# A change to a kernel

A Trainium2 kernel in Tile. Each change is traced through the code before it is run; then its result is given, and at the end why.

## The inputs

From the reference program:

~~~python
D_MODEL = 2048
BATCH = 1
SEQ = 256
DEPTH = 1
CHUNK = 64
SSD_HEAD_DIM = 64
SSD_INNER = D_MODEL
SSD_HEADS = SSD_INNER // SSD_HEAD_DIM
SSD_GROUPS = 8
SSD_HEADS_PER_GROUP = SSD_HEADS // SSD_GROUPS
SSD_STATE = 128
CONV_WIDTH = 4
XBC_DIM = SSD_INNER + 2 * SSD_GROUPS * SSD_STATE
S5_WIDTH = D_MODEL // 2
S5_GROUP_CH = 16
S5_GROUPS = S5_WIDTH // S5_GROUP_CH
S5_STATE = 64
N_EXPERT_GROUPS = 4
EXPERTS_PER_GROUP = 8
N_EXPERTS = N_EXPERT_GROUPS * EXPERTS_PER_GROUP
TOP_K_INNER = 2
EXPERT_FF = D_MODEL // 4
MOE_BLOCK = 128
IN_SIZES = (SSD_INNER, XBC_DIM, SSD_HEADS, S5_WIDTH, 2 * D_MODEL)
IN_DIM = sum(IN_SIZES)
IN_SPLITS = tuple(int(s) for s in np.cumsum(IN_SIZES)[:-1])
RMS_EPS = 1e-6
kernel_name = "hybrid_ssd_s5_hmoe_block"
~~~

The reference program's inputs, by name, type and shape:

~~~text
x: float32 [1, 256, 2048]
norm_mix_w: float32 [1, 2048]
w_in: float32 [1, 2048, 11296]
conv_w: float32 [1, 4, 4096]
conv_b: float32 [1, 4096]
dt_bias: float32 [1, 32]
a_log: float32 [1, 32]
d_ssd: float32 [1, 32]
norm_ssd_w: float32 [1, 2048]
w_a_up: float32 [1, 2048, 2048]
s5_lambda_re: float32 [1, 64, 64]
s5_lambda_im: float32 [1, 64, 64]
s5_log_dt: float32 [1, 64]
s5_b_re: float32 [1, 64, 64, 16]
s5_b_im: float32 [1, 64, 64, 16]
s5_c_re: float32 [1, 64, 16, 64]
s5_c_im: float32 [1, 64, 16, 64]
s5_d: float32 [1, 1024]
w_glu: float32 [1, 1024, 1024]
w_b_up: float32 [1, 1024, 2048]
gate_b: float32 [1, 4096]
w_out: float32 [1, 2048, 2048]
norm_ffn_w: float32 [1, 2048]
w_route_group: float32 [1, 2048, 4]
b_route_group: float32 [1, 4]
w_route_expert: float32 [1, 2048, 32]
b_route_expert: float32 [1, 32]
w_exp_gate: float32 [1, 32, 2048, 512]
w_exp_up: float32 [1, 32, 2048, 512]
w_exp_down: float32 [1, 32, 512, 2048]
norm_final_w: float32 [2048]
~~~

## The kernel

This version passes the check below. Parts that the changes do not touch are left out, as marked.

~~~python
import math
from collections import deque
import numpy as np
import concourse.bass as bass
import concourse.tile as tile
from concourse import mybir
F32 = mybir.dt.float32
F32R = mybir.dt.float32r
BF16 = mybir.dt.bfloat16
AF = mybir.ActivationFunctionType
ALU = mybir.AluOpType
PSUM = bass.MemoryType.PSUM
DRAM = bass.MemoryType.DRAM
P = 128
T = 256
DM = 2048
KT = DM // P
NH = 32
NG = 8
S5W = 1024
NGP = 32
IN_DIM = 11296
C_Z, C_X, C_B, C_C, C_DT, C_U, C_GA, C_GB = 0, 2048, 4096, 5120, 6144, 6176, 7200, 9248
MAGIC = 12582912.0
TWO_PI = 2.0 * math.pi
CW1 = 6.28125
CW2 = float(np.float32(TWO_PI - CW1) // np.float32(2.0 ** -21) * np.float32(2.0 ** -21))
CW3 = TWO_PI - CW1 - CW2
EPS = 1e-6
TWO_PI_DN = float(np.nextafter(np.float32(TWO_PI), np.float32(0)))
NE = 32
CONST_COLS = {}
def make_consts():
    parts, off = [], 0
    def add(name, a):
        nonlocal off
        a = np.asarray(a, np.float32)
        b = np.zeros((P, a.shape[1]), np.float32)
        b[: a.shape[0]] = a
        CONST_COLS[name] = (off, a.shape[1])
        off += a.shape[1]
        parts.append(b)
    p = np.arange(P)
    tri = (p[None, :] >= p[:, None])
    add("ident", np.eye(P))
    add("iota", np.broadcast_to(np.arange(64), (P, 64)))
    add("mask", np.concatenate([tri, np.ones((P, P)), tri], 1))
    add("below", p[:, None] < p[None, :])
    add("bmB", (p[:, None] // 64) == np.arange(2)[None])
    add("bmC", ((p[:, None] // 16) % 2) == np.arange(2)[None])
    add("e32", (np.arange(32)[:, None] % 2) == (p[None, :] // 64))
    add("stk", (p[:, None] % 32) == np.arange(32)[None])
    add("sel", (np.arange(32)[:, None] // 2) == np.arange(16)[None])
    return np.concatenate(parts, 1)
CONSTS = make_consts()
VEC = {}
def _vec_layout():
    o = 0
    for n, r in (("nmix", 16), ("convb", 32), ("nssd", 16), ("s5d", 8), ("gateb", 32), ("nffn", 16)):
        VEC[n] = o
        o += r
    return o
NV1 = _vec_layout()
def hybrid_block(tc, A, cst_d, out_d, dbg=None, upto="all", cap=64):
    nc = tc.nc
    V, S, PE, SP, G = nc.vector, nc.scalar, nc.tensor, nc.sync, nc.gpsimd
    dbg = dbg or {}
    opened = []
    def dump(name, ap, dst=None):
        if name in dbg:
            SP.dma_start(out=dbg[name] if dst is None else dst(dbg[name]), in_=ap)
    def pool(name, bufs=1, side="left", space=None):
        kw = {"reuse_waits": "tile"} if space is None else {"space": space}
        p = tc.tile_pool(name=name, bufs=bufs, side=side, **kw)
        opened.append(p)
        return p, p.__enter__()
    def close(p):
        opened.remove(p)
        p.__exit__(None, None, None)
    x_d = A["x"][0]
    w_in = A["w_in"][0]
    const_m, const = pool("const", side="right")
    wp_m, wp = pool("wp", side="left")
    ps_m, ps = pool("ps", side="left", space=PSUM)
    dr_m, dr = pool("dr", space=DRAM)
    def psA(shape, name):
        return ps.tile(shape, F32, tag="mm", name=name, bufs=2)
    def psB(shape, name, tag, bufs):
        return ps.tile(shape, F32, tag=tag, name=name, bufs=bufs)
    CA = P + 64
    cstA = const.tile([P, CA], F32, name="cstA")
    cstB = const.tile([P, CONSTS.shape[1] - CA], F32, name="cstB")
    cstC = const.tile([P, 480], F32, name="cstC")
    def C(name, rows=P):
        o, n = CONST_COLS[name]
        return cstA[:rows, o:o + n] if o < CA else cstB[:rows, o - CA:o - CA + n]
    ident = C("ident")
    iota = C("iota")
    UW = 4
    EARLY = 2.0
    SLACK = 5.0
    SLACK2 = 3.5
    EX1 = 11
    RAWB = 3
    WHB = 4
    WLB = 4
    WARM = 16
    DISC = 14.0
    HOLD = 1.5
    HOLD2 = 2.0
    HOLD3 = 2.0
    WARM0 = 18
    WARM1 = 8
    WARM2 = 14
    class Stream:
        def __init__(self):
            self.units = []
            self.raw = {}
            self.wh = {}
            self.split = {}
            self.nl = 0
            self.nh = 0
            self.ns = 0
        def load(self):
            if self.nl >= len(self.units):
                return
            u = self.units[self.nl]
            t = wp.tile([P, UW, 512], F32, name="raw", bufs=RAWB)
            src = u["w"][u["k0"] * P:(u["k0"] + UW) * P, u["c0"]:u["c0"] + 512].rearrange("(k p) n -> p k n", p=P)
            n = 2 if self.nl == 0 else UW
            for k in range(0, UW, n):
                SP.dma_start(out=t[:, k:k + n], in_=src[:, k:k + n])
            self.raw[self.nl] = t
            self.nl += 1
        def hi_next(self):
            i, h = divmod(self.nh, 2)
            if i >= len(self.units):
                return
            wh = wp.tile([P, 2, 512], F32R, name="wh", bufs=WHB)
            S.activation(wh, self.raw[i][:, 2 * h:2 * h + 2], AF.Copy)
            self.wh[self.nh] = wh
            self.nh += 1
        def lo_next(self, eng=None):
            i, h = divmod(self.ns, 2)
            if i >= len(self.units):
                return
            wl = wp.tile([P, 2, 512], F32R, name="wl", bufs=WLB)
            wh = self.wh.pop(self.ns)
            (eng or V).tensor_tensor(wl, self.raw[i][:, 2 * h:2 * h + 2], wh.bitcast(F32), op=ALU.subtract)
            self.split[self.ns] = (wh, wl)
            if h == 1:
                del self.raw[i]
            self.ns += 1
    st = Stream()
    def add_block(w, c0, kt, hi, lo, evac, mode="w", before=None):
        for k0 in range(0, kt, UW):
            st.units.append(dict(w=w, c0=c0, k0=k0, first=(k0 == 0), last=(k0 + UW == kt), hi=hi, lo=lo,
                                 evac=evac, mode=mode, before=before if k0 == 0 else None))
# ... lines 159 to 161 left out
        def __init__(self, *tiles):
            self.tiles = tiles
        def __getitem__(self, ix):
            return self.tiles[ix[1]][:, 0]
    def mm_half(hh):
        i, h = divmod(hh, 2)
        u = st.units[i]
        if u["first"] and h == 0:
            if u["mode"] == "w":
                accs[u["evac"]] = psA([P, 4, T], "acc")
            elif i < len(st.units) - 4:
                accs[u["evac"]] = psA([P, 2, 512], "acc")
            else:
                accs[u["evac"]] = Two(psA([P, 2, 512], "acc"), psB([P, 1, 512], "accb", "bu", 2))
        acc = accs[u["evac"]]
        wh, wl = st.split.pop(hh)
        if hh == 0:
            for n, (a, lo) in enumerate(((wh, False), (wl, False), (wh, True))):
                for k in range(2):
                    x = u["lo" if lo else "hi"](k)
                    for cb in range(4):
                        PE.matmul(acc[:, cb], a[:, k, cb * P:cb * P + P], x, start=n + k == 0 and cb % 2 == 0,
                                  stop=False, skip_group_check=True)
            return None
        for k2 in range(2):
            k = u["k0"] + 2 * h + k2
            hi, lo = u["hi"](k), u["lo"](k)
            fk = u["first"] and h == 0 and k2 == 0
            lk = u["last"] and h == 1 and k2 == 1
            if u["mode"] == "w":
                for cb in range(4):
                    cs = slice(cb * P, cb * P + P)
                    PE.matmul(acc[:, cb], wh[:, k2, cs], hi, start=fk and cb % 2 == 0, stop=False,
                              skip_group_check=True)
                    PE.matmul(acc[:, cb], wh[:, k2, cs], lo, start=False, stop=False,
                              skip_group_check=True)
                    PE.matmul(acc[:, cb], wl[:, k2, cs], hi, start=False, stop=lk,
                              skip_group_check=True)
            else:
                for tb in range(2):
                    ts = slice(tb * P, tb * P + P)
                    PE.matmul(acc[:, tb], hi[:, ts], wh[:, k2], start=fk, stop=False)
                    PE.matmul(acc[:, tb], lo[:, ts], wh[:, k2], start=False, stop=False)
                    PE.matmul(acc[:, tb], hi[:, ts], wl[:, k2], start=False, stop=lk)
        return acc if u["last"] and h == 1 else None
    hT_m, hTp = pool("hT", side="left")
    hTh = hTp.tile([P, KT, T], F32R, name="hTh")
    hTl = hTp.tile([P, KT, T], F32R, name="hTl")
# ... lines 210 to 212 left out
    xt = [init.tile([P, DM], F32, name=f"x{b}", tag=f"x{b}") for b in range(2)]
    rows = init.tile([P, 2, P], F32, name="rows")
    s5t = init.tile([NGP + 4, 16, P], F32, name="s5q")
    s5q, nfr = s5t[:NGP], s5t[NGP:NGP + 4, 0:4].rearrange("p a b -> p (a b)")
    s5s = init.tile([NGP, 4], F32, name="s5s")
    bn = init.tile([P, 2, NGP, 16], F32, name="bn")
    cn = init.tile([P, 2, 8, 64], F32, name="cn")
    wdt = init.tile([P, KT, NH], F32, name="wdt")
    dsk = const.tile([NH, 1], F32, name="dsk")
    drow = init.tile([P, 2, NH], F32, name="drow")
    for h in range(2):
        SP.dma_start(out=xt[0][:, 1024 * h:1024 * h + 1024], in_=x_d[0:P, 1024 * h:1024 * h + 1024])
    S.dma_start(out=s5s[:, 0:2], in_=A["s5_log_dt"][0].rearrange("(a b) -> a b", b=2))
    S.dma_start(out=s5q[:, 0], in_=A["s5_lambda_re"][0].rearrange("(a b) n -> a (b n)", b=2))
    S.dma_start(out=s5q[:, 1], in_=A["s5_lambda_im"][0].rearrange("(a b) n -> a (b n)", b=2))
    SP.dma_start(out=cstA, in_=cst_d[:, :CA])
    SP.dma_start(out=rows[VEC["nmix"]:VEC["nmix"] + 16, 0], in_=A["norm_mix_w"][0].rearrange("(r p) -> r p", p=P))
    for h in range(2):
# ... lines 231 to 235 left out
    def load_early():
        for n, src in (("convb", A["conv_b"]), ("nssd", A["norm_ssd_w"]),
                       ("s5d", A["s5_d"]), ("gateb", A["gate_b"])):
            r = src.shape[-1] // P
            SP.dma_start(out=rows[VEC[n]:VEC[n] + r, 0], in_=src[0].rearrange("(r p) -> r p", p=P))
        SP.dma_start(out=nfr, in_=A["norm_ffn_w"][0].rearrange("(q n) -> q n", n=512))
        SP.dma_start(out=rows[:, 1], in_=A["conv_w"][0].rearrange("k (r p) -> (k r) p", p=P))
    def load_rest():
        SP.dma_start(out=wdt, in_=w_in[:, C_DT:C_DT + NH].rearrange("(k p) n -> p k n", p=P))
        SP.dma_start(out=cstB, in_=cst_d[:, CA:])
        for j, (bs, cs) in enumerate((("s5_b_re", "s5_c_re"), ("s5_b_im", "s5_c_im"))):
            SP.dma_start(out=bn[:, j], in_=A[bs][0].rearrange("(a b) n c -> (b n) a c", b=2))
            SP.dma_start(out=cn[:, j], in_=A[cs][0].rearrange("(a b) c n -> (b c) a n", b=8))
    cols = const.tile([P, P], F32, name="cols")
    kcol = const.tile([P, 5], F32, name="kcol")
    for j, v in enumerate((EPS, math.pi / 2, -math.pi / 2, -0.5, -0.25)):
        V.memset(kcol[:, j:j + 1], v)
    k_eps, k_hpi, k_nhpi, k_nhalf, k_nquart = (kcol[:, j:j + 1] for j in range(5))
    ones, wcols = cstC[:, 0:P], cstC[:, P:2 * P]
    V.memset(ones, 1.0)
    def vcol(n, j):
        o = VEC[n] + j
        return cols[:, o:o + 1]
    def wcol(k, ct):
        return wcols[:, k * 32 + ct:k * 32 + ct + 1]
    hgb, dch, sd = cstC[:, 416:448], cstC[:, 448:464], cstC[:NH, 464:480]
    def prep_cols():
        pt = psB([P, 2, P], "ptc", "ssd", 2)
        nf = VEC["nffn"]
        PE.transpose(pt[:, 0, :nf], rows[:nf, 0], ident[:nf, :nf])
        for k in range(4):
            PE.transpose(pt[:, 0, nf + 4 * k:nf + 4 * k + 4], nfr[:, k::4], ident[NGP:NGP + 4, NGP:NGP + 4])
        PE.transpose(pt[:, 1], rows[:, 1], ident)
        V.tensor_copy(cols[:, 16:nf], pt[:, 0, 16:nf])
        V.tensor_copy(cols[:, nf:nf + 16].rearrange("p (q k) -> p k q", k=4),
                      pt[:, 0, nf:nf + 16].rearrange("p (k q) -> p k q", q=4))
        V.tensor_copy(wcols, pt[:, 1])
        V.tensor_scalar(hgb, cols[:, VEC["gateb"]:VEC["gateb"] + 32], 0.5, None, op0=ALU.mult)
    def prep_dch():
        V.tensor_scalar(sd, C("sel", NH), dsk, None, op0=ALU.mult)
        pt = psB([P, 16], "ptd", "ssd", 2)
        PE.matmul(pt, C("e32", NH), sd, start=True, stop=True)
        V.tensor_copy(dch, pt)
    uT = up.tile([P, 8, T], F32, name="uT")
    lB = s5.tile([P, 8, 2, P], F32, name="lB", tag="lB")
    lC = s5.tile([P, 2, 8, P], F32, name="lC", tag="lC")
    c_mag = s5.tile([P, NGP], F32, name="c_mag")
    tA = s5.tile([P, NGP, 16], F32, name="tA")
    tB = s5.tile([P, NGP, 16], F32, name="tB")
    S5 = {}
    def tt(o, a, b, op):
        V.tensor_tensor(o, a, b, op=op)
    def ts(o, a, s1, s2, op0, op1):
        V.tensor_scalar(o, a, s1, s2, op0=op0, op1=op1)
    def gt(o, a, b, op):
        G.tensor_tensor(o, a, b, op=op)
    def gs(o, a, s1, s2, op0, op1=ALU.bypass):
        G.tensor_scalar(o, a, s1, s2, op0=op0, op1=op1)
    def s5_disc():
# ... lines 295 to 302 left out
        MB = MAGIC / 32768.0
# ... lines 304 to 317 left out
        S.activation(sn, f, AF.Sin, scale=math.pi)
        S.activation(cs_, f, AF.Abs)
        S.activation(cs_, cs_, AF.Sin, scale=-math.pi, bias=k_hpi[:NGP])
# ... lines 321 to 340 left out
        yield 0.0
        pt = psB([P, 5, NGP], "pts", "bu", 2)
        for j, src in enumerate((mag, fh, fl, cr, ci)):
            PE.transpose(pt[:, j], src, ident[:NGP, :NGP])
        ccol = init.tile([P, 5, NGP], F32, name="ccol")
        yield 0.0
# ... lines 347 to 350 left out
    hT32 = init.tile([P, KT, T], F32, name="hT32", tag="hT32")
    ssq = const.tile([P, 4], F32, name="ssq")
    rr = const.tile([P, 2], F32, name="rr")
    def norm_first():
        dgt = init.tile([P, 2, P], F32, name="dg", tag="dg")
        dg = [dgt[:, b] for b in range(2)]
        junk = hT32[:, 8:16].rearrange("p a b -> p (a b)")
        S.activation(ssq[:, 0:1], kcol[:, 0:1], AF.Sqrt)
        warm = psB([P, P], "warm", "ssd", 2)
        for n in range(WARM0):
            PE.matmul(warm, ones, ones, start=(n == 0), stop=(n == WARM0 - 1))
        ptn = psB([P, 16], "ptn", "bu", 2)
        PE.transpose(ptn, rows[:16, 0], ident[:16, :16])
        sqp = init.tile([P, 2, 3], F32, name="sqp")
        def squares(b):
            x = xt[b]
            S.activation(junk[:, :1024], x[:, :1024], AF.Square, accum_out=sqp[:, b, 0:1])
            S.activation(junk[:, 1024:1536], x[:, 1024:1536], AF.Square, accum_out=sqp[:, b, 1:2])
            V.scalar_tensor_tensor(junk[:, 1536:], x[:, 1536:], 1.0, x[:, 1536:],
                                   op0=ALU.mult, op1=ALU.mult, accum_out=sqp[:, b, 2:3])
            V.tensor_reduce(ssq[:, b:b + 1], sqp[:, b], axis=mybir.AxisListType.X, op=ALU.add)
        def warm_up(n):
            warm = psB([P, P], "warm", "ssd", 2)
            for i in range(n):
                PE.matmul(warm, ones, ones, start=(i == 0), stop=(i == n - 1))
        def root(b):
            S.activation(rr[:, b:b + 1], ssq[:, b:b + 1], AF.Sqrt, scale=1.0 / DM, bias=k_eps)
            V.reciprocal(rr[:, b:b + 1], rr[:, b:b + 1])
            V.tensor_scalar(dg[b], ident, rr[:, b:b + 1], None, op0=ALU.mult)
        tags = deque((("bu", 2), ("ssd", 2)) * 4)
        lag = deque()
        def turn_pe(q, b):
            pt = psB([P, 4, P], "pth", *tags.popleft())
            for k in range(4):
                kk = q * 4 + k
                PE.matmul(pt[:, k], xt[b][:, kk * P:(kk + 1) * P], dg[b], start=(k == 0), stop=(k == 3),
                          skip_group_check=True)
            return pt
        def turn_out(q, b, pt):
            ks, ts_ = slice(q * 4, q * 4 + 4), slice(b * P, b * P + P)
            V.tensor_tensor(hT32[:, ks, ts_], pt,
                            cols[:, q * 4:q * 4 + 4, None].to_broadcast([P, 4, P]), op=ALU.mult)
            S.activation(hTh[:, ks, ts_], hT32[:, ks, ts_], AF.Copy)
            lag.append((ks, ts_))
        def turn(q, b):
            turn_out(q, b, turn_pe(q, b))
        def finish():
            ks, ts_ = lag.popleft()
            V.tensor_tensor(hTl[:, ks, ts_], hT32[:, ks, ts_], hTh[:, ks, ts_].bitcast(F32), op=ALU.subtract)
# ... lines 400 to 430 left out
    acs_d = dr.tile([NH, T], F32, name="acs_d")
    def prep_dt():
# ... lines 433 to 438 left out
        part = init.tile([P, T], F32, name="dtpart", tag="dg")
# ... lines 440 to 446 left out
        v = init.tile([P, 8, 2, NH], F32, name="dtv")
# ... lines 448 to 475 left out
        acsT = init.tile([NH, T], F32, name="acsT")
# ... lines 477 to 483 left out
    def prep_c():
        cx = init.tile([P, 2, 8, 2, 64], F32, name="cx", tag="x1")
# ... lines 486 to 497 left out
    def prep_s5():
        ccol = S5["ccol"]
        sc = init.tile([P, 6, NGP, 16], F32, name="sc", tag="hT32")
# ... lines 501 to 508 left out
        i16 = init.tile([P, 16], F32, name="i16")
# ... lines 510 to 517 left out
        bx = init.tile([P, 2, NGP, 2, 16], F32, name="bx", tag="x0")
# ... lines 519 to 535 left out
    def tab_gen():
        def phase(gp):
            d = s5.tile([P, 16, 16], F32, name="s5d", bufs=2)
            V.tensor_tensor(d, tA[:, gp, :, None].to_broadcast([P, 16, 16]),
                            tB[:, gp, None, :].to_broadcast([P, 16, 16]), op=ALU.add)
            return d.rearrange("p a b -> p (a b)")
        d = phase(0)
        yield 0.35
        for gp in range(NGP):
            while len(tabs) >= 2:
                yield None
            e = s5.tile([P, T], F32, name="s5e")
            tab = s5.tile([P, 2, T], F32, name="s5tab", bufs=2)
# ... lines 549 to 559 left out
    def rot_gen():
        def project(ct, jj):
            bus = {}
            for j in (2 * jj, 2 * jj + 1):
                bu = psB([P, 2, T], "bu", "bu", 2)
                bus[j] = bu
            for c in range(2):
                for j in (2 * jj, 2 * jj + 1):
                    rs = slice(32 * j, 32 * j + 32)
                    PE.matmul(bus[j][:, c], lB[rs, ct, c], uT[rs, ct], start=(c == 0), stop=(c == 1),
                              skip_group_check=True)
            return bus
        def outputs(ct, pr):
            sy = psB([P, T], "sy", "bu", 2)
            for n, (m, w) in enumerate(((0, 0), (2, 0), (1, 1), (3, 1))):
                for j in range(4):
                    PE.matmul(sy[32 * j:32 * j + 32], lC[:, w, ct, 32 * j:32 * j + 32], pr[j][:, m],
                              start=(n == 0), stop=(n == 3))
            return sy
        def close_ct(ct, sy):
            V.scalar_tensor_tensor(uT[:, ct], uT[:, ct], vcol("s5d", ct), sy, op0=ALU.mult, op1=ALU.add)
            queue("gelu", gelu_gen(ct))
# ... lines 582 to 584 left out
        for ct in range(8):
            pr = {}
            for j in range(4):
# ... lines 588 to 592 left out
                t1 = s5.tile([P, 2, T], F32, name="s5t1")
                t2 = s5.tile([P, 2, T], F32, name="s5t2")
# ... lines 595 to 606 left out
                qq = s5.tile([P, 2, T], F32, name="s5q2", tag="s5t2")
# ... lines 608 to 610 left out
                pp = s5.tile([P, 4, T], F32, name="s5p", tag="s5p", bufs=4)
# ... lines 612 to 628 left out
        late["vh"] = s5.tile([P, 8, T], F32R, name="vh", tag="lB")
        late["vl"] = s5.tile([P, 8, T], F32R, name="vl", tag="lC")
# ... lines 631 to 636 left out
    def gelu_gen(ct):
        a = s5.tile([P, T], F32, name="gelu")
# ... lines 639 to 641 left out
        V.scalar_tensor_tensor(a, a, 0.044715, u, op0=ALU.mult, op1=ALU.mult)
        V.tensor_tensor(a, a, u, op=ALU.add)
        yield 0.9
        S.activation(a, a, AF.Tanh, scale=math.sqrt(2.0 / math.pi))
        yield 0.0, 0.3
        V.scalar_tensor_tensor(u, a, 1.0, u, op0=ALU.add, op1=ALU.mult)
        late.setdefault("v", []).append(ct)
        yield 0.4
    def ev_u(c0):
        def f(acc):
            S.activation(uT[:, c0:c0 + 4], acc, AF.Copy)
            yield 0.0, 1.0
        return f
# ... lines 655 to 658 left out
    R = {}
    SSD = {"done": 0}
    def open_ssd():
        run_all("ev")
        run_all("prep", "prep2", "prep3")
        close(init_m)
        SSD["ys_m"], yp = pool("ysp", side="right")
        SSD["yp"] = yp
        SSD["ys"] = yp.tile([P, 16, T], F32, name="ys")
        SSD["m"], sp = pool("ssd", side="left")
        SSD["p"] = sp
    def conv(acc, ct0, dst):
        sp = SSD["p"]
        cvs = {}
        def stage0(cb):
            cvs[cb] = sp.tile([P, T], F32, name="cv", bufs=2)
            S.activation(cvs[cb], acc[:, cb], AF.Identity, scale=wcol(3, ct0 + cb), bias=vcol("convb", ct0 + cb))
# ... lines 676 to 688 left out
    def ev_bc(name, half):
        def f(acc):
            while half == 1 and "cbm" not in SSD:
                yield None
            t = SSD["p"].tile([P, 4, T], F32, name=name)
            SSD[name] = t
            yield from conv(acc, (16 if name == "Bt" else 24) + 4 * half, t)
            if name == "Ct":
                SSD["cb", half] = (SSD["Bt"], SSD["Ct"])
                queue("ssd", cb_gen(half))
            yield 0.0, 0.3
        return f
    def cb_gen(half):
        Bt, Ct = SSD.pop(("cb", half))
        cbm = SSD["p"].tile([P, 4, 3 * P], F32, name="cbm")
        SSD["cbm", half] = cbm
        prev = None
        for g in range(5):
            if g < 4:
                pc = psB([P, 3 * P], "pc", "ssd", 2)
                PE.matmul(pc[:, 0:T], Bt[:, g, 0:P], Ct[:, g], start=True, stop=False, skip_group_check=True)
                PE.matmul(pc[:, T:], Bt[:, g, P:], Ct[:, g, P:], start=False, stop=True, skip_group_check=True)
            if prev is not None:
                V.tensor_tensor(cbm[:, g - 1], prev, C("mask"), op=ALU.mult)
# ... lines 713 to 716 left out
    def ev_x(j):
        def f(acc):
            while SSD["done"] < 2 * j - 2:
                yield None
            t = SSD["p"].tile([P, 4, T], F32, name="xT", bufs=2)
            SSD["x", j] = t
            yield from conv(acc, 4 * j, t)
            queue("ssd", ssd_gen(2 * j))
            queue("ssd", ssd_gen(2 * j + 1))
            yield 0.0, 0.3
        return f
    def ssd_gen(g):
        sp = SSD["p"]
        xT = SSD["x", g // 2]
        c2 = 2 * (g % 2)
        hs = slice(4 * g, 4 * g + 4)
        def load_bc(n):
            t = sp.tile([P, 4, T], F32, name="bc")
            src = acs_d[4 * n:4 * n + 4]
            G.dma_start(out=t.rearrange("p a b -> p (a b)"),
                        in_=bass.AP(tensor=src.tensor, offset=src.offset, ap=[[0, P], [1, 4 * T]]))
            SSD["bc", n] = t
# ... lines 739 to 743 left out
        D = sp.tile([P, 4, 3 * P], F32, name="D", bufs=1)
# ... lines 745 to 748 left out
        if g < 7:
            load_bc(g + 1)
        ptx = psB([P, 2, 2 * P], "ptx", "ssd", 2)
        for b in range(2):
            for e in range(2):
                PE.transpose(ptx[:, b, e * P:(e + 1) * P], xT[:, c2 + e, b * P:(b + 1) * P], ident)
        yield 2.4, 0.0, 0.9
        S.activation(D, D, AF.Exp)
        S.activation(ssq[:, 0:1], kcol[:, 0:1], AF.Silu)
        xd = sp.tile([P, 2, 4, 64], F32, name="xd", bufs=1)
# ... lines 759 to 763 left out
        yield 1.7, 0.0, 0.0, HOLD3
        py = psB([P, 2, T], "py", "ssd", 2)
        for e in range(2):
            for (s0, m0, n, t0) in ((0, 0, T, 0), (1, T, P, P)):
                for h2 in range(2):
                    h = 2 * e + h2
                    PE.matmul(py[64 * h2:64 * h2 + 64, e, t0:t0 + n], xd[:, s0, h], D[:, h, m0:m0 + n],
                              start=(e == 0 and s0 == 0), stop=(s0 == 1), skip_group_check=True)
        yield 0.0, 0.0, 2.6
        for e in range(2):
            ct = 2 * g + e
            V.scalar_tensor_tensor(SSD["ys"][:, ct], xT[:, c2 + e], dch[:, ct:ct + 1], py[:, e], op0=ALU.mult, op1=ALU.add)
        SSD["done"] = g + 1
        if g == 7:
# ... lines 778 to 785 left out
    def ev_z(j):
        def f(acc):
# ... lines 788 to 790 left out
            sz = pl.tile([P, 4, T], F32, name="sz", tag=tag)
            S.activation(sz, acc, AF.Silu)
            if j == 0:
                late["sq"] = SSD["yp"].tile([P, T], F32, name="sqacc")
# ... lines 795 to 807 left out
    def ya_gen():
# ... lines 809 to 814 left out
        late["yah"] = p.tile([P, 16, T], F32R, name="yah")
        late["yal"] = p.tile([P, 16, T], F32R, name="yal")
        ys = SSD["ys"]
        for j in range(4):
            while j not in zdone:
                yield None
            for ct in range(4 * j, 4 * j + 4):
                S.activation(late["yah"][:, ct], ys[:, ct], AF.Copy, scale=vcol("nssd", ct))
            yield 0.0, 1.6
            for ct in range(4 * j, 4 * j + 4):
# ... lines 825 to 829 left out
    def rn_gen():
        pr = psB([P, T], "prn", "ssd", 2)
        PE.matmul(pr, ones, late["sq"], start=True, stop=True)
        rh = late["ya"].tile([P, T], F32, name="rh")
        late["rh"] = rh
        yield 0.0, 0.0, 0.2
        S.activation(rh, pr, AF.Sqrt, scale=1.0 / DM, bias=k_eps)
        yield 0.0, 1.6
        V.reciprocal(rh, rh)
        V.tensor_scalar(rh, rh, 0.5, None, op0=ALU.mult)
        yield 2.0
    for j in range(4):
        add_block(w_in, C_Z + 512 * j, KT, hi, lo, ev_z(j))
    def open_gates():
        dump("yg", SSD["ys"])
        close(SSD["ys_m"])
        late["ga_m"], late["gp"] = pool("ga", side="right")
        late["ga"] = late["gp"].tile([P, 16, T], F32, name="ga")
    def open_gb():
        run_all("ev")
        close(late["ya_m"])
        late["gb_m"], late["gp"] = pool("gb", side="right")
        late["gb"] = late["gp"].tile([P, 16, T], F32, name="gb")
    def ev_g(n, j):
        def f(acc):
            if n == "ga" and j == 0:
                while "ya_done" not in SSD:
                    yield None
                open_gates()
            for cb in range(4):
                ct = 4 * j + cb
                o = ct + (16 if n == "gb" else 0)
                S.activation(late[n][:, ct], acc[:, cb], AF.Tanh, scale=0.5, bias=hgb[:, o:o + 1])
                if cb % 2 == 1:
                    yield 0.0, 0.8
# ... lines 865 to 867 left out
    def ev_a(j):
        def f(acc):
            g = late["ga"][:, 4 * j:4 * j + 4]
            V.scalar_tensor_tensor(g, g, 1.0, acc, op0=ALU.add, op1=ALU.mult)
            yield 1.15
            V.tensor_tensor(g, g, late["rh"][:, None, :].to_broadcast([P, 4, T]), op=ALU.mult)
            yield 1.15
        return f
# ... lines 876 to 879 left out
    def need_v():
# ... lines 881 to 884 left out
        late["x1"] = p.tile([P, 2, DM], F32, name="x1")
        R["tri"] = cstC[:, 256:384].bitcast(BF16).rearrange("p (j n) -> p j n", j=2)
        V.tensor_copy(R["tri"][:, 0], C("below"))
        V.tensor_copy(R["tri"][:, 1], ones)
        R["wr"] = cstB[:, 0:576].rearrange("p (k n) -> p k n", n=36)
        R["iota1"], R["prio"], R["br"] = cstB[:, 576:640], cstB[:, 640:648], cstB[:, 648:684]
        R["ss"] = cstB[:, 684:692].rearrange("p (b n) -> p b n", b=2)
# ... lines 892 to 895 left out
        for o, n, w, b_ in ((0, 4, "w_route_group", "b_route_group"), (4, 32, "w_route_expert", "b_route_expert")):
            for q in range(4):
                G.dma_start(out=R["wr"][:, 4 * q:4 * q + 4, o:o + n],
                            in_=A[w][0, 512 * q:512 * q + 512].rearrange("(p k) n -> p k n", k=4))
            src = A[b_]
            G.dma_start(out=R["br"][:, o:o + n], in_=bass.AP(tensor=src.tensor, offset=src.offset, ap=[[0, P], [1, n]]))
        nf = VEC["nffn"]
        gt(R["wr"], R["wr"], cols[:, nf:nf + 16, None].to_broadcast([P, KT, 36]), ALU.mult)
        late["mg_m"], p = pool("mg", side="left")
        late["mgp"] = p
        late["mg"] = [p.tile([P, 2, 4, T], F32R, name="mg", tag=f"mg{i}") for i in range(4)]
    def ev_glu(j):
        def f(acc):
            cs = slice(4 * j, 4 * j + 4)
            th = late["gp"].tile([P, 4, T], F32, name="gth")
# ... lines 911 to 913 left out
            yh = s5.tile([P, 4, T], F32R, name="yh", tag="s5p", bufs=4)
            yl = s5.tile([P, 4, T], F32R, name="yl", tag="s5p", bufs=4)
            late["y", j] = (yh, yl)
            S.activation(yh, uT[:, cs], AF.Copy, scale=0.25)
            yield 1.1, 2.0
            V.scalar_tensor_tensor(yl, uT[:, cs], 0.25, yh.bitcast(F32), op0=ALU.mult, op1=ALU.subtract)
# ... lines 920 to 924 left out
    def ev_b(j):
        def f(acc):
# ... lines 927 to 932 left out
            mh, ml = late["mg"][j][:, 0], late["mg"][j][:, 1]
            S.activation(mh, t, AF.Copy)
            yield 0.0, 1.0
            V.tensor_tensor(ml, t, mh.bitcast(F32), op=ALU.subtract)
# ... lines 937 to 940 left out
    def need_y():
        run_all("ev")
        for b in range(2):
            SP.dma_start(out=late["x1"][:, b], in_=x_d[b * P:(b + 1) * P])
# ... lines 945 to 948 left out
    def open_out():
        run_all("ev")
        close(late["gb_m"])
        close(late["ga_m"])
        close(s5_m)
        close(up_m)
        late["x1p_m"], p = pool("x1p", side="right")
        late["x1p"] = p
        for i in range(EX1):
            ex1 = pool(f"ex1{i}", side="right")[1]
            EXF.append(slot_half(f"ew{i}", ex1, 2) if i < 2 else slot_full(ex1, f"ew{i}"))
    def o_add(j, b, acc):
        x = late["x1"][:, b, 512 * j:512 * j + 512]
        V.tensor_tensor(x, x, acc[:, b], op=ALU.add)
    def o_square(j, b, acc, eng=None):
        x = late["x1"][:, b, 512 * j:512 * j + 512]
        if (b if eng is None else eng) == 0:
            S.activation(acc[:, b], x, AF.Square, accum_out=R["ss"][:, b, j:j + 1])
        else:
            V.scalar_tensor_tensor(acc[:, b], x, 1.0, x, op0=ALU.mult, op1=ALU.mult, accum_out=R["ss"][:, b, j:j + 1])
    def r_turn(j, b):
        if b == 0:
            R["xT"] = late["x1p"].tile([P, 4, T], F32, name="x1T", bufs=2)
        pt = psB([P, 4, P], "ptr", "ssd", 2)
        for k in range(4):
            PE.transpose(pt[:, k], late["x1"][:, b, 512 * j + k:512 * j + 512:4], ident)
        if b == 0:
            S.activation(R["xT"][:, :, :P], pt, AF.Copy)
        else:
            V.tensor_copy(R["xT"][:, :, P:], pt)
    def r_partial(j):
        for k in range(4):
            PE.matmul(R["lgT"], R["wr"][:, 4 * j + k], R["xT"][:, k], start=(j == 0 and k == 0),
                      stop=(j == 2 and k == 3))
    def r_merge():
        R["lg"] = accs[st.units[-1]["evac"]].tiles[0][:, 1, :72].rearrange("p (b n) -> p b n", b=2)
        for b in range(2):
            PE.matmul(R["lg"][:, b], cstC[:36, b * P:b * P + P], ident[:36, :36], start=(b == 0), stop=False,
                      skip_group_check=True)
    def r_logits(j, b):
        for k in range(4):
            PE.matmul(R["lg"][:, b], R["xT"][:, k, b * P:b * P + P], R["wr"][:, 4 * j + k],
                      start=False, stop=(k == 3), skip_group_check=True)
    def ev_o(j):
        def f(acc):
            for b in range(2):
                o_add(j, b, acc)
            yield 1.2
            for b in range(2):
                o_square(j, b, acc)
            queue("rt", rt_gen(j))
            yield 0.6, 0.6
        return f
    def rt_gen(j):
        if j == 0:
            R["lgT"] = psB([36, T], "lgT", "bu", 2)
        for b in range(2):
            r_turn(j, b)
        if j == 2:
            S.activation(ssq[:, 0:1], kcol[:, 0:1], AF.Sqrt)
        yield 0.6, 0.5, 0.9, HOLD2
        r_partial(j)
        yield 0.0, 0.0, 0.9, HOLD2 if j == 2 else 0.0
        if j == 2:
            S.activation(cstC[:36, 0:2 * P], R["lgT"], AF.Copy)
            yield 0.0, 0.4, 0.0, HOLD2
            r_merge()
            yield 0.0, 0.0, 0.2
    def last_unit_of_out():
        u = st.units[-1]
        n = 2 * len(st.units)
        acc = accs[u["evac"]]
        w = [st.split.pop(n - 2), st.split.pop(n - 1)]
        def mm(tb, ks):
            ts = slice(tb * P, tb * P + P)
            for k in ks:
                hi, lo = u["hi"](u["k0"] + k), u["lo"](u["k0"] + k)
                wh, wl = w[k // 2]
                PE.matmul(acc[:, tb], hi[:, ts], wh[:, k % 2], start=False, stop=False)
                PE.matmul(acc[:, tb], lo[:, ts], wh[:, k % 2], start=False, stop=False)
                PE.matmul(acc[:, tb], hi[:, ts], wl[:, k % 2], start=False, stop=(k == 3))
        run_all("ev")
        run_all("rt")
        mm(0, range(4))
        o_add(3, 0, acc)
        mm(1, range(2))
        o_square(3, 0, acc)
        r_turn(3, 0)
        mm(1, range(2, 4))
        r_logits(3, 0)
        x4 = late["x1"][:, 1, 1536:2048].rearrange("p (c k) -> p c k", k=4)
        a4 = acc[:, 1].rearrange("p (c k) -> p c k", k=4)
        for h in range(2):
            hs = slice(2 * h, 2 * h + 2)
            V.tensor_tensor(x4[:, :, hs], x4[:, :, hs], a4[:, :, hs], op=ALU.add)
        o_square(3, 1, acc, 0)
        for h in range(2):
            hs = slice(2 * h, 2 * h + 2)
            pt = psB([P, 2, P], "ptr", "ssd", 2)
            for k in range(2):
                PE.transpose(pt[:, k], x4[:, :, 2 * h + k], ident)
            V.tensor_copy(R["xT"][:, hs, P:], pt)
        r_logits(3, 1)
    for j in range(4):
# ... lines 1053 to 1055 left out
    Q = {n: deque() for n in ("ev", "prep", "prep2", "prep3", "ssd", "rt", "tab", "rot", "gelu")}
    def queue(name, gen):
        Q[name].append(gen)
    clk = {"now": 0.0, "P": 0.0, "D": 0.0, "A": 0.0}
    ready = {n: 0.0 for n in Q}
    def spend(d, a, p):
        fin = clk["P"]
        for e, c in (("D", d), ("A", a), ("P", p)):
            if c:
                clk[e] = max(clk[e], clk["now"]) + c
        if d or a or p:
            fin = max(clk[e] for e, c in (("D", d), ("A", a), ("P", p)) if c)
        return fin + 0.2
    def advance(name):
        while Q[name]:
# ... lines 1071 to 1075 left out
            if c is None:
                return False
            c = tuple(c) if isinstance(c, tuple) else (c,)
            ready[name] = spend(*(c + (0.0, 0.0))[:3]) + sum(c[3:])
            return True
        return None
    def pump():
        for name in ("ev", "ssd", "rt", "prep2", "prep", "prep3", "rot", "tab", "gelu"):
            while Q[name] and ready[name] <= clk["now"] + EARLY:
                if max(clk["D"], clk["A"]) > clk["now"] + (SLACK2 if name in ("rot", "tab", "gelu") else SLACK):
                    break
                if not advance(name):
                    break
    def run_all(*names):
        while any([advance(n) is not None for n in names]):
            pass
    chunks = [(w, 2 * p + e, q) for p in range(NE // 2) for ws in (("w_exp_gate", "w_exp_up"), ("w_exp_down",))
              for q in range(4) for w in ws for e in range(2)]
    EXF = deque()
    EXT = {}
    EXN = {"n": 0}
    def slot_full(pl, tag, keep=True, bufs=1):
        return lambda: [pl.tile([P, 4, 512], F32, name="ew", tag=tag, bufs=bufs)], keep, 1
    def slot_half(tag, pl=wp, bufs=WHB):
        return lambda: [pl.tile([P, 2, 512], F32, name="ewh", tag=tag, bufs=bufs) for _ in range(2)], True, 2
    def ex_load(most=99):
        while most > 0 and EXF and EXN["n"] < len(chunks):
            n = EXN["n"]
            pair = n in (len(chunks) - 6, len(chunks) - 4, len(chunks) - 2)
            if pair and len(EXF) < 2:
                return
            dmas = []
            for w, e, q in chunks[n:n + 1 + pair]:
# ... lines 1109 to 1114 left out
                EXT[w, e, q] = (parts, kn, slot)
                if pair and kn == 4:
                    dmas += [(0, parts[0][:, 0:2], src[:, 0:2]), (1, parts[0][:, 2:4], src[:, 2:4])]
                else:
# ... lines 1119 to 1123 left out
    def ex_get(w, e, q):
        parts, kn, _ = EXT[w, e, q]
        return lambda k: parts[k // kn][:, k % kn]
    def ex_free(w, e, q):
        slot = EXT.pop((w, e, q))[2]
        if slot[1]:
            EXF.append(slot)
    def mg_slot(i):
        j = i - (len(st.units) - 4)
        if j >= 0:
            EXF.append(slot_full(late["mgp"], f"mg{j}"))
    freed = {"raw": 0, "wh": 0, "wl": 0}
    def stream_slots():
        n = len(st.units)
        if st.nl == n:
            while freed["raw"] < RAWB - len(st.raw):
                EXF.append(slot_full(wp, "raw", keep=False, bufs=RAWB))
                freed["raw"] += 1
        for tag, left in (("wh", len(st.wh) + len(st.split)), ("wl", len(st.split))):
            if min(st.nh, st.ns) == 2 * n:
                while freed[tag] + 2 <= WHB - left:
                    EXF.append(slot_half(tag))
                    freed[tag] += 2
# ... lines 1147 to 1160 left out
    for hh in range(2 * last_unit):
# ... lines 1162 to 1185 left out
        if h == 1:
            mg_slot(i)
        if i == S5_FROM and h == 0:
            queue("tab", tab_gen())
            queue("rot", rot_gen())
# ... lines 1191 to 1208 left out
    r2 = m2.tile([P, 2], F32, name="r2")
    V.tensor_reduce(r2, R["ss"], axis=mybir.AxisListType.X, op=ALU.add)
    S.activation(r2, r2, AF.Sqrt, scale=1.0 / DM, bias=k_eps)
    V.reciprocal(r2, r2)
    xgt = [late["x1p"].tile([P, 8, P], F32, name="xg", tag="x1T", bufs=2) for _ in range(2)]
    scr = [xgt[j].rearrange("p k n -> p (k n)") for j in range(2)]
    free = [0, 0]
    def small(shape, j=0):
        n = int(np.prod(shape))
        o, free[j] = free[j], free[j] + -(-n // 8) * 8
        t = scr[j][:, o:o + n]
        if len(shape) == 1:
            return t
        names = "abcd"[:len(shape)]
        return t.rearrange("p (" + " ".join(names) + ") -> p " + " ".join(names), **dict(zip(names, shape)))
    L = small([2, 36])
# ... lines 1225 to 1227 left out
    for b in range(2):
        V.scalar_tensor_tensor(L[:, b], R["lg"][:, b], r2[:, b:b + 1], R["br"], op0=ALU.mult, op1=ALU.add)
    def bc(ap, shape):
        return ap.to_broadcast([P, 2] + shape)
    def red(o, a, op):
        V.tensor_reduce(o, a, axis=mybir.AxisListType.X, op=op)
    def first_max(vals, n, nm):
        m = small([2, 1])
        red(m[:, :, 0], vals, ALU.max)
        eq = small([2, n], 1)
        for b in range(2):
            V.scalar_tensor_tensor(eq[:, b], vals[:, b], m[:, b], R["prio"][:, 8 - n:], op0=ALU.is_equal, op1=ALU.mult)
        pm = small([2, 1])
        red(pm[:, :, 0], eq, ALU.max)
        V.tensor_tensor(eq, eq, bc(pm, [n]), op=ALU.is_equal)
        return m, eq
    warm = psA([P, 4, T], "warm")[:, 0, :P]
    for n in range(WARM):
        PE.matmul(warm, ident, x1[:, n % 2, 0:P], start=(n == 0), stop=(n == WARM - 1))
    lgv = L[:, :, 0:4]
    mg, oh = first_max(lgv, 4, "g")
# ... lines 1249 to 1251 left out
    V.tensor_tensor(pl_, le, ohb, op=ALU.mult)
# ... lines 1253 to 1255 left out
    V.tensor_tensor(ex, lgv, bc(mg, [4]), op=ALU.subtract)
# ... lines 1257 to 1263 left out
    V.tensor_reduce(r8, df8, axis=mybir.AxisListType.X, op=ALU.add)
    a8 = small([2, 8])
    V.tensor_scalar(a8, r8, 2.0, None, op0=ALU.is_lt)
    a8b = a8[:, :, None, :].to_broadcast([P, 2, 4, 8])
    A32b = small([32]).bitcast(BF16).rearrange("p (b g e) -> p b g e", b=2, g=4)
    V.tensor_tensor(A32b, a8b, ohb, op=ALU.mult)
    A32 = small([2, 4, 8])
    V.tensor_tensor(A32, a8b, ohb, op=ALU.mult)
    A2 = A32.rearrange("p b g e -> p b (g e)")
    A2b = A32b.rearrange("p b g e -> p b (g e)")
    rk = psB([P, 2, NE], "rk", "ssd", 2)
    rt_ = psB([P, NE], "rt", "ssd", 2)
    below, all1 = R["tri"][:, 0], R["tri"][:, 1]
    PE.matmul(rk[:, 0], below, A2b[:, 0], start=True, stop=False, skip_group_check=True)
    PE.matmul(rk[:, 1], all1, A2b[:, 0], start=False, stop=False, skip_group_check=True)
    PE.matmul(rk[:, 1], below, A2b[:, 1], start=False, stop=True, skip_group_check=True)
    PE.matmul(rt_, all1, A2b[:, 0], start=True, stop=False)
    PE.matmul(rt_, all1, A2b[:, 1], start=False, stop=True)
    slot = cstC[:, 416:480].rearrange("p (b e) -> p b e", b=2)
    V.scalar_tensor_tensor(slot, rk, 1.0, A2, op0=ALU.add, op1=ALU.mult)
    W32 = m2.tile([P, 2, 4, 8], F32, name="W32")
    W2 = W32.rearrange("p b g e -> p b (g e)")
    wov = m2.tile([P, 2, NE], F32, name="wov")
    flag = m2.tile([P, 2], F32, name="flag")
    cnt = cstC[:, 384:416]
    S.activation(cnt, rt_, AF.Copy)
    flagi = m2.tile([P, 1], mybir.dt.int32, name="flagi")
    def weights():
        V.tensor_reduce(flag[:, 0:1], cnt, axis=mybir.AxisListType.X, op=ALU.max)
        oh1, oh2, ma, e2 = small([2, 8], 1), small([2, 8], 1), small([2, 8], 1), small([2, 1], 1)
        V.tensor_scalar(oh1, r8, 0.0, None, op0=ALU.is_equal)
        V.tensor_scalar(oh2, r8, 1.0, None, op0=ALU.is_equal)
        V.tensor_tensor(ma, oh2, oh1, op=ALU.subtract)
        V.tensor_tensor(ma, ma, s8, op=ALU.mult)
# ... lines 1298 to 1302 left out
        V.scalar_tensor_tensor(w1, e2, 1.0, pg, op0=ALU.add, op1=ALU.mult)
        V.reciprocal(w1, w1)
        V.tensor_tensor(e2, e2, w1, op=ALU.mult)
        V.tensor_tensor(oh1, oh1, bc(w1, [8]), op=ALU.mult)
        V.tensor_tensor(oh2, oh2, bc(e2, [8]), op=ALU.mult)
        V.tensor_tensor(oh1, oh1, oh2, op=ALU.add)
# ... lines 1309 to 1315 left out
    GX = {}
    def xg(k, w=1):
        return xgt[k // 8][:, k % 8:k % 8 + w]
    def sel_gen(p):
        gx = m2.tile([P, 2, 2, 64], F32, name="gx")
# ... lines 1321 to 1325 left out
        for q in range(4):
            n = 2 if p == 0 and q == 0 else 4
            for k0 in range(0, 4, n):
                pt = pe.tile([P, n, P], F32, name="pxg", tag="misc", bufs=2)
# ... lines 1330 to 1344 left out
        pt = pe.tile([P, 2, P], F32, name="pgw", tag="misc", bufs=2)
# ... lines 1346 to 1351 left out
    ACC = {}
    def comb(p, n):
        for b in range(2):
            pc = pe.tile([P, 512], F32, name="pcb", tag="pcb", bufs=2)
            PE.matmul(pc, GX[p][:, b], ACC["y"][:, n], start=True, stop=True)
            a = ACC[b][:, n]
            V.tensor_tensor(a, x1[:, b, 512 * n:512 * n + 512] if p == 0 else a, pc, op=ALU.add)
            if p == NE // 2 - 1:
                if b == 0:
                    S.activation(pc, a, AF.Square, accum_out=ACC["ss"][:, b, n:n + 1])
                else:
                    V.scalar_tensor_tensor(pc, a, 1.0, a, op0=ALU.mult, op1=ALU.mult,
                                           accum_out=ACC["ss"][:, b, n:n + 1])
    nfin = cstC[:16, 256:384]
    G.dma_start(out=nfin, in_=A["norm_final_w"].rearrange("(r p) -> r p", p=P))
    def step(g):
        if g is not None:
            next(g, None)
    def take(kind=1):
        slot = next(s_ for s_ in EXF if s_[2] == kind)
        EXF.remove(slot)
        return slot[0]()[0]
# ... lines 1374 to 1380 left out
    for p in range(NE // 2):
        last = p == NE // 2 - 1
        pg_ = pe.tile([P, 512], F32, name="pg")
        pu_ = pe.tile([P, 512], F32, name="pu")
        for q in range(4):
            for w, o in (("w_exp_gate", pg_), ("w_exp_up", pu_)):
# ... lines 1387 to 1394 left out
                if p == NE // 2 - 2 and w == "w_exp_gate" and q == 1:
                    wf = take()
                    for m in range(4):
                        pt = pe.tile([P, 512], F32, name="pwf", tag="misc", bufs=2)
# ... lines 1399 to 1409 left out
        V.tensor_tensor(sg, sg, pu_, op=ALU.mult)
        sel = sel_gen(p + 1) if not last else None
        if p == 0:
            for b in range(2):
                ACC[b] = wp.tile([P, 4, 512], F32, name="accx", tag="raw", bufs=RAWB)
            ACC["y"] = wp.tile([P, 4, 512], F32, name="y", tag="raw", bufs=RAWB)
        if last:
            ACC["ss"] = m2.tile([P, 2, 4], F32, name="fss")
            S.activation(rr[:, 0:1], kcol[:, 0:1], AF.Sqrt)
        pt = pe.tile([P, 4, P], F32, name="pat", tag="misc", bufs=2)
# ... lines 1420 to 1423 left out
        for n in range(4):
            pd = pe.tile([P, 512], F32, name="pd", bufs=2)
# ... lines 1426 to 1443 left out
    def final_scale():
        V.tensor_reduce(rr, ACC["ss"], axis=mybir.AxisListType.X, op=ALU.add)
        S.activation(rr, rr, AF.Sqrt, scale=1.0 / DM, bias=k_eps)
        V.reciprocal(rr, rr)
    final_scale()
    over = nc.values_load(flagi[0:1, 0:1], min_val=0, max_val=1)
    with tc.If(over > 0):
        hT = [take() for _ in range(2)]
        hk = lambda k, b: hT[k // 8][:].rearrange("p a n -> p (a n)")[:, (k % 8) * T + b * P:(k % 8) * T + b * P + P]
        for b in range(2):
            for k in range(KT):
                pt = pe.tile([P, P], F32, name="poh", tag="misc", bufs=2)
# ... lines 1456 to 1461 left out
        with tc.For_i(0, NE, 1) as e:
            def load(n):
                src = A[n][0, bass.ds(e, 1)].rearrange("o a b -> (o a) b")
                for q in range(4):
                    if n == "w_exp_down":
                        sq = src[:, 512 * q:512 * q + 512].rearrange("(k p) n -> p k n", p=P)
                    else:
                        sq = src[512 * q:512 * q + 512].rearrange("(p k) n -> p k n", p=P)
                    SP.dma_start(out=ow[q], in_=sq)
            for n in ("w_exp_gate", "w_exp_up"):
                load(n)
                for b in range(2):
                    po = pe.tile([P, 512], F32, name="pg")
# ... lines 1475 to 1483 left out
            for b in range(2):
                pt = pe.tile([P, 512], F32, name="pat", tag="misc", bufs=2)
# ... lines 1486 to 1488 left out
                for n in range(4):
                    pc = pe.tile([P, 512], F32, name="pcb", tag="pcb", bufs=2)
# ... lines 1491 to 1507 left out
_INS = ["x", "norm_mix_w", "w_in", "conv_w", "conv_b", "dt_bias", "a_log", "d_ssd", "norm_ssd_w", "w_a_up",
# ... lines 1509 to 1511 left out
_OUTS = [((1, T, DM), "float32")]
def kernel(**inputs):
# ... lines 1514 to 1517 left out
    def put(name, a):
        arrays[f"in_{name}_dram"] = a
        return nc.dram_tensor(f"in_{name}_dram", a.shape, mybir.dt.from_np(a.dtype), kind="ExternalInput").ap()
# ... lines 1521 to 1524 left out
    out_d = nc.dram_tensor("out_0_dram", shape, mybir.dt.from_np(np.dtype(dtype)), kind="ExternalOutput").ap()
# ... lines 1526 to 1531 left out
~~~

## The check

Each version is built for the chip and then run in the instruction-level simulator with its race detector on. The run must end, and the outputs must be finite and agree with the reference within bounds. A version can fail by a data race, a semaphore race, a deadlock, NaN or inf, wrong values, a read of memory that it has not written, or a refusal by the build. The simulator fills memory that was never written with NaN and refuses most reads of bytes that still belong to an earlier tile. Tile gives a tile its slot at its first write; tiles of one tag take their slots in the order in which the code first writes them, while other ready work may be reordered; a deadlock over slots is found when the kernel is built.

## Change 1, to the kernel above

~~~diff
--- before.py
+++ after.py
@@ -978,13 +978,15 @@
             V.tensor_copy(R["xT"][:, :, P:], pt)
     def r_partial(j):
         for k in range(4):
-            PE.matmul(R["lgT"], R["wr"][:, 4 * j + k], R["xT"][:, k], start=(j == 0 and k == 0),
-                      stop=(j == 2 and k == 3))
+            o = 64 * (k % 2)
+            PE.matmul(R["lgT"][o:o + 36], R["wr"][:, 4 * j + k], R["xT"][:, k], start=(j == 0 and k < 2),
+                      stop=(j == 2 and k > 1))
     def r_merge():
         R["lg"] = accs[st.units[-1]["evac"]].tiles[0][:, 1, :72].rearrange("p (b n) -> p b n", b=2)
         for b in range(2):
-            PE.matmul(R["lg"][:, b], cstC[:36, b * P:b * P + P], ident[:36, :36], start=(b == 0), stop=False,
-                      skip_group_check=True)
+            for o in (0, 64):
+                PE.matmul(R["lg"][:, b], cstC[o:o + 36, b * P:b * P + P], ident[o:o + 36, o:o + 36],
+                          start=(b == 0 and o == 0), stop=False, skip_group_check=True)
     def r_logits(j, b):
         for k in range(4):
             PE.matmul(R["lg"][:, b], R["xT"][:, k, b * P:b * P + P], R["wr"][:, 4 * j + k],
@@ -1001,7 +1003,7 @@
         return f
     def rt_gen(j):
         if j == 0:
-            R["lgT"] = psB([36, T], "lgT", "bu", 2)
+            R["lgT"] = psB([P, T], "lgT", "bu", 2)
         for b in range(2):
             r_turn(j, b)
         if j == 2:
@@ -1010,8 +1012,9 @@
         r_partial(j)
         yield 0.0, 0.0, 0.9, HOLD2 if j == 2 else 0.0
         if j == 2:
-            S.activation(cstC[:36, 0:2 * P], R["lgT"], AF.Copy)
-            yield 0.0, 0.4, 0.0, HOLD2
+            for o in (0, 64):
+                S.activation(cstC[o:o + 36, 0:2 * P], R["lgT"][o:o + 36], AF.Copy)
+            yield 0.0, 0.8, 0.0, HOLD2
             r_merge()
             yield 0.0, 0.0, 0.2
     def last_unit_of_out():
~~~

### Trace

1. The diff, hunk by hunk.
- `r_partial`: the output moves from `R["lgT"]` to `R["lgT"][o:o + 36]` with `o = 64 * (k % 2)`. `start` is set for k = 0, 1 of j = 0, and `stop` for k = 2, 3 of j = 2.
- `r_merge`: two matmuls per b, with operands `cstC[o:o + 36, ...]` and `ident[o:o + 36, o:o + 36]` for o = 0, 64, both into `R["lg"][:, b]`.
- `rt_gen`: `lgT` grows from [36, 256] to [128, 256] fp32, tag "bu", 2 bufs.
- `rt_gen`, j = 2: one ScalarE copy becomes two, into `cstC[0:36, 0:256]` and `cstC[64:100, 0:256]`. The yield cost goes from 0.4 to 0.8.

2. Space of `lgT`. 256 fp32 columns take 1 KiB per partition, before and after, padded to one bank. Tag "bu" already holds `psB([P, 2, T], "bu", "bu", 2)` at 2 KiB. The number and order of "bu" tiles do not change, so slot waits stay as they were.

3. `r_partial` by hand. Group E writes partitions 0-35 (quadrants 0, 1). Group O writes partitions 64-99 (quadrants 2, 3).
- j = 0: k = 0 E start, k = 1 O start, k = 2 E adds, k = 3 O adds.
- j = 1: no flags; E, O, E, O add.
- j = 2: k = 0, 1 add; k = 2 stops E, k = 3 stops O.
Does O's start wipe E's bits? The Trainium skill, "PSUM — Partial Sum Buffer", states that a first matmul clears the bits of the bank only on the quadrants it writes, and that groups in different quadrants of one bank are independent. O clears quadrants 2 and 3 only, so E's sum survives. E collects `wr` rows 0, 2, 4, ..., 10 and O rows 1, 3, ..., 11, which together are the twelve rows of the old group.

4. Legality of these matmuls. Both operands span all 128 partitions, so the row position is 0 for each. The output starts at partition 0 or 64, both allowed column positions, with 36 columns. These are different column tiles on disjoint partitions of one bank, which TensorE may write at once. These calls carry no `skip_group_check`, and two groups are now open in one bank. The quadrants are disjoint, the same shape as the `sy[32 * j:32 * j + 32]` groups in `outputs`, and no printed hardware rule is broken. This closes on step 3's quadrant independence.

5. The two copies. `S.activation(cstC[o:o + 36, 0:2 * P], R["lgT"][o:o + 36], AF.Copy)` reads partitions 0-35 and then 64-99, all 256 columns, all written by E or O. Partitions 36-63 and 100-127 of `lgT` are never written and never read. Input and output start on the same partition, a quadrant boundary. Both copies run on ScalarE after the stops of j = 2, ordered by the tile dependency on `lgT`.

6. What the second copy overwrites. `cstC[:, 0:P]` is `ones` and `cstC[:, P:2 * P]` is `wcols`; rows 64-99 of both are now lost as well. Does a later reader need them?
- `ones` is read in `norm_first`, in `rn_gen`, and at `V.tensor_copy(R["tri"][:, 1], ones)` in `need_v`. `need_v` also creates `R["wr"]`, which `r_partial(0)` needs, so that copy is traced before `rt_gen(2)`.
- `wcol` is read only in `conv`, during the in-projection.
- The later warm-up uses `ident`, and the rank matmuls use `R["tri"]` at columns 256-383, outside 0-255.
The left-out line at 1399-1409 may use a broadcast operand; it is not guessed at. Any full-height use of `ones` after this point would already meet rows 0-35 overwritten. Among the printed lines, no reader follows.

7. `r_merge` values. `R["lg"]` is `tiles[0][:, 1, :72]`, bank 1 of the last `psA([P, 2, 512])` tile. Bank 0 holds token block 0; block 1 lives in `accb`.
- b = 0, o = 0: start clears the bits of the bank on all four quadrants and writes columns 0-35.
- b = 0, o = 64: adds onto columns 0-35.
- b = 1, o = 0: columns 36-71, bits clear, overwrites.
- b = 1, o = 64: adds.
`ident[64:100, 64:100]` is a 36 × 36 identity, so each matmul transposes its half. Executed one after another, the result is E + O, the right partial logits.

8. Neighbours on TensorE in `r_merge`. Are the four matmuls executed one after another?
- For o = 0, both operands start at SBUF partition 0 with K = 36, so the row position is 0.
- For o = 64, both start at partition 64, so the row position is 64.
The Trainium skill, "TensorE: Matmul & The Clock Gate", states that the row of the tile position comes from where the operands start, and that matmuls in distinct row groups run concurrently, starting a few nanoseconds apart. Rows 0-35 and rows 64-99 occupy disjoint row groups. In-order start and end therefore do not keep the two from overlapping.
The outputs are both `R["lg"][:, b]`: the same bank, all four quadrants, and the same 36 columns. The Trainium skill, "PSUM — Partial Sum Buffer", states that different row tiles may not access one bank at the same time, that software must synchronise them, and that such a pair raises the collision error at four or more fp32 columns. Here there are 36.

9. Does anything order the pair? Tile gives two TensorE instructions queue order only, which suffices except across row tiles; its remedy is a separate PSUM tile per row tile. `rot_gen.project` does this, with one `bu` tile per `rs` slice in the alternating loop. `r_merge` has one tile, no instruction between the o = 0 and o = 64 matmuls, and no explicit dependency. The read-after-write waits on the two ScalarE copies gate each matmul on its own input, and do not make the second wait for the first to complete. Before the change every matmul here used row position 0. After it the sequence is rows 0, 64, 0, 64 into one bank: three adjacent pairs from different row tiles, with nothing between them.

10. Remaining places. `r_logits(3, b)` adds with full-height operands and unchanged flags onto columns whose bits `r_merge` set. The yield cost only shifts `ready["rt"]` in the emission heuristic, and `run_all("rt")` in `last_unit_of_out` still drains `rt_gen(2)` before `r_logits`. The main loop and `advance` are partly left out and are not touched by the diff.

11. Weighing. Space, written bytes, accumulation bits and arithmetic all close in steps 2 to 7. The open item is `r_merge`, where TensorE writes from row tiles 0 and 64 go back to back into one bank and the same columns with no ordering, on every schedule. A build refusal over the interleaved groups in `r_partial` or over the tile shapes is possible, but no printed line shows it. The expected first failure is a PSUM bank conflict reported as a data race at the second matmul of `r_merge`.

Verdict before the run: it fails with a data race (chance of passing: 20 in 100).

### Result

The version failed with a data race.

~~~text
PsumBankConflict: PSUM bank conflict (core 0): PE WRITE(acc_9516) and the earlier PE WRITE(acc_9516) both use PSUM bank 7, partitions 0-31, and nothing orders them: the earlier instruction is PE instruction #6410 and engine PE is only synchronized with PE instructions through #6385. PSUM collision: two Tensor Engine matmuls from different row tiles (stationary operands at SBUF partitions 0 and 64, tiling mode 64x128) write the same PSUM bank quadrant (partitions 0-127 and 0-127) without ordering. The PE array runs different row tiles of one tiling mode concurrently; on trn2 this is NRT error 1004 (PSUM_COLLISION) at 4 or more fp32 columns per matmul and silently wrong sums at 1-2 columns.
Prior Instruction I-9636 :  PE Matmult wait:S[Activation_49]>=662 out=[dt.float32@acc_9516_set+512:[[1024, 128], [1, 36]]] in=[dt.float32@cstA_68_set:[[192, 36], [1, 36]], dt.float32@cstC_70_set:[[480, 36], [1, 128]]] start_tensor_calc=True stop_tensor_calc=False tile_size=(64, 128) tile_position=(0, 0) 
Current Instruction I-9637 :  PE Matmult wait:S[Activation_49]>=663 out=[dt.float32@acc_9516_set+512:[[1024, 128], [1, 36]]] in=[dt.float32@cstA_68_set+12352:[[192, 36], [1, 36]], dt.float32@cstC_70_set+30720:[[480, 36], [1, 128]]] start_tensor_calc=False stop_tensor_calc=False tile_size=(64, 128) tile_position=(64, 0) 
~~~

## Trying a fix

Steps 8 and 9 found this: I-9636 and I-9637 are the o = 0 and o = 64 matmuls of b = 0, rows 0 and 64, both into acc_9516+512. A repair must put all four merge matmuls on one row tile, so that queue order suffices.

~~~diff
--- before.py
+++ after.py
@@ -986,5 +986,5 @@
         for b in range(2):
             for o in (0, 64):
-                PE.matmul(R["lg"][:, b], cstC[o:o + 36, b * P:b * P + P], ident[o:o + 36, o:o + 36],
+                PE.matmul(R["lg"][:, b], cstC[:, b * P:b * P + P], ident[:, o:o + 36],
                           start=(b == 0 and o == 0), stop=False, skip_group_check=True)
     def r_logits(j, b):
~~~

With 128 rows in both operands every merge matmul sits at row 0. The columns of `ident[:, o:o + 36]` pick rows o to o + 35; the other rows of `cstC` meet zeros, and they hold finite `ones`, `wcols` or copied sums, so no NaN enters. Flags, tiles and space are unchanged. What remains is a hidden fault in left-out lines, or a routing tie moved by the new sum order; both look small. Chance of passing: 91 in 100.

The patched version passed the check.

The pass confirms that full-height operands put the four `r_merge` matmuls on one row tile, which cures the fault; the patched version was not run on a chip. "A repair must put all four merge matmuls on one row tile" is too strong: separate PSUM tiles or a completion wait would also do. Given up is the first matmul's independence of the second copy's rows. The printed lines show no other place to mend.

## Why change 1 failed

The deciding rule is the one cited at the end of step 8: different row tiles of one tiling mode must not write one bank × quadrant at once, and software has to order them. A chip would be harmed too (not run). The original `r_merge` was safe because both of its matmuls used row position 0, where queue order is enough.

The trace in hindsight. Steps 8 and 9 decided it, and both hold: they took the row positions from the operands' start partitions and saw that the waits on the copies gate only each matmul's own input. The doubt in steps 4 and 11 about a refusal of the two open groups in `r_partial` is settled: the build accepted them, and the patched version keeps those lines. Step 4 leaned partly on a likeness to `outputs`. Step 6 could search only the printed lines for later readers of `ones` and `wcols`; the patched version keeps both copies and passed, so the check met no harmful reader. Step 10 is wrong that the yield cost only shifts `ready["rt"]`: `spend` also moves `clk["A"]`, which `pump` compares for every queue, so the order in which other work is emitted can move as well. The fault does not turn on that.

To carry over. When a change splits a matmul's contraction into slices that start at different SBUF partitions, read off each slice's row position and check whether neighbouring matmuls from different row tiles write the same PSUM bank and quadrant. TensorE queue order does not keep two of one tiling mode apart: they need, for example, operands that put them on one row tile, separate PSUM tiles, or a wait on completion or an explicit drain.
